# A change to a kernel

A Trainium2 kernel in Tile. Each change is traced through the code before it is run; then its result is given, and at the end why.

## The inputs

From the reference program:

~~~python
D_MODEL = 1024
BATCH = 1
SEQ = 1024
DEPTH = 1
GRID_W = 64
CTX_LEN = 256
EPS = 1e-6
DA_HEADS = 4
DA_D = 64
DA_DV = 2 * DA_D
ROPE_AXIS_DIM = DA_D // 2
ROPE_THETA = 10000.0
Q_BLOCK = 128
GDN_HEADS = 4
GDN_DK = 128
GDN_DV = 128
CONV_K = 3
CHUNK = 64
N_EXPERTS = 16
EXPERT_FF = 1024
CAP_FACTOR = 2
DA_QK = DA_HEADS * 2 * DA_D
DA_V = DA_HEADS * DA_DV
GDN_QK = GDN_HEADS * GDN_DK
GDN_V = GDN_HEADS * GDN_DV
GDN_QKV = 2 * GDN_QK + GDN_V
GDN_AB = 2 * 2 * GDN_HEADS
D_MIX = DA_V + GDN_V
IN_SPLIT_POINTS = (DA_QK, 2 * DA_QK, 2 * DA_QK + DA_V, 2 * DA_QK + DA_V + GDN_QKV, 2 * DA_QK + DA_V + GDN_QKV + GDN_V)
IN_COLS = 2 * DA_QK + DA_V + GDN_QKV + GDN_V + GDN_AB
SSM_WIDTH = D_MODEL // 2
SSM_GROUP = 16
SSM_GROUPS = SSM_WIDTH // SSM_GROUP
SSM_STATE = 64
N_HEADS = 8
HEAD_DIM = 64
ATTN_WIDTH = N_HEADS * HEAD_DIM
KV_DIM = HEAD_DIM
IDX_HEADS = 4
IDX_DIM = 64
INDEX_TOPK = 256
N_BRANCH = 2
D_FF = -(-8 * D_MODEL // (3 * 256)) * 256
RMS_EPS = 1e-6
DT_MIN = 1e-3
def setup_inputs(seed=0):
    out = dict(first_inputs(seed))
    for name, value in second_inputs(seed + 1).items():
        if name != "x":
            out[name + "_2"] = value
    return out
def setup_inputs(seed=0):
    import zlib
    import numpy as np
    out = dict(_drawn_inputs(seed))
    spreads = {}
    factors = {'b_mod': 3.756,
     'norm1_g': 3.579,
     'gdn_norm_g': 4.614,
     'lam_q1': 6.201,
     'lam_k1': 2.882,
     'lam_q2': 8.0,
     'lam_k2': 5.76,
     'da_subln_g': 4.333,
     'norm2_g': 4.183,
     'norm1_g_2': 5.786,
     'A_re_2': 64.0,
     'A_im_2': 33.184,
     'log_dt_2': 35.656,
     'B_re_2': 47.48,
     'B_im_2': 47.736,
     'C_re_2': 45.928,
     'C_im_2': 47.12,
     'b_glu_2': 48.995,
     'q_norm_g_2': 8.0,
     'k_norm_g_2': 8.0,
     'idx_k_norm_g_2': 8.0,
     'norm2_g_2': 3.576}
    for name, (base, spread) in spreads.items():
        noise = np.random.default_rng([zlib.crc32(name.encode()), seed]).standard_normal(out[name].shape)
        drawn = base * np.exp(spread * noise) if base else spread * noise
        out[name] = jnp.asarray(drawn.astype(out[name].dtype))
    for name, factor in factors.items():
        out[name] = (out[name] * factor).astype(out[name].dtype)
    return out
~~~

## The kernel

This version passes the check below. Parts that the changes do not touch are left out, as marked.

~~~python
import math
from contextlib import ExitStack
from itertools import chain
import numpy as np
import concourse.bass as bass
import concourse.tile as tile
from concourse import mybir
from concourse.masks import make_identity
F32 = mybir.dt.float32
F32R = mybir.dt.float32r
BF = mybir.dt.bfloat16
I32 = mybir.dt.int32
# ... lines 13 to 16 left out
PSUM = bass.MemoryType.PSUM
DRAM = bass.MemoryType.DRAM
D = 1024
L = 1024
LC = 256
NT = L + LC
# ... lines 23 to 25 left out
class Ctx:
    def __init__(self, tc, I, out):
        self.tc, self.nc, self.I, self.out = tc, tc.nc, I, out
        self.pjb = None
        self.sub = self.nc.vector.tensor_sub
    def pool(self, es, name, bufs=1, space=None, side=None):
        kw = {} if space is None else {"space": space}
        if side:
            kw["side"] = side
        if space is not DRAM:
            kw["reuse_waits"] = "tile"
        return es.enter_context(self.tc.tile_pool(name=name, bufs=bufs, **kw))
    def mm(self, out, lhsT, rhs, start, stop):
        self.nc.tensor.matmul(out, lhsT, rhs, start=start, stop=stop, skip_group_check=True)
    def mm3(self, out, a, b, start, stop):
        self.mm(out, a[0], b[0], start, False)
        self.mm(out, a[0], b[1], False, False)
        self.mm(out, a[1], b[0], False, stop)
# ... lines 44 to 55 left out
    def wblock(self, w, c0, n, per=4):
# ... lines 57 to 70 left out
    nc, I = K.nc, K.I
    K.ident = cst.tile([128, 128], F32, name="ident")
    make_identity(nc, K.ident)
    K.mhalf = cst.tile([128, 1], F32, name="mhalf")
    nc.vector.memset(K.mhalf, -0.5)
    K.ones = cst.tile([128, 128], F32, name="ones")
    nc.vector.memset(K.ones, 1.0)
    K.epsc = cst.tile([128, 1], F32, name="epsc")
    nc.vector.memset(K.epsc, EPS)
    K.iotap = cst.tile([128, 1], F32, name="iotap")
    nc.gpsimd.iota(K.iotap, pattern=[[0, 1]], base=0, channel_multiplier=1, allow_small_or_imprecise_dtypes=True)
    K.iota1 = cst.tile([128, 128], F32, name="iota1")
    nc.gpsimd.iota(K.iota1, pattern=[[1, 128]], base=1, channel_multiplier=0, allow_small_or_imprecise_dtypes=True)
def vectors(K, cst):
    nc, I = K.nc, K.I
    st = cst.tile([128, 128], F32, name="vecstage")
    nc.gpsimd.memset(st, 0.0)
    K.col = {}
# ... lines 89 to 93 left out
        K.col[name] = (r, n)
        r += n
    K.nrows = r
# ... lines 97 to 99 left out
        K.col[name] = (r, 1)
        r += 1
    assert r <= 128
    K.vst = st
    K.vec = cst.tile([128, 128], F32, name="vec")
def vcol(K, name, i=0, n=1):
    r, _ = K.col[name]
    return K.vec[:, r + i:r + i + n]
def stage_norm1(K, cst, hp):
    nc, I, tc = K.nc, K.I, K.tc
    K.hh = hp.tile([128, 8, NT], F32R, name="hh")
    K.hl = hp.tile([128, 8, NT], F32R, name="hl")
    with ExitStack() as s:
        wk = K.pool(s, "n1w", 2)
        ps = K.pool(s, "n1p", 4, PSUM)
# ... lines 115 to 117 left out
        K.sct = cst.tile([128, 8, 32], F32, name="sct")
        nc.gpsimd.memset(K.sct, 0.0)
        cps = ps.tile([128, 512], F32, name="tp")
        nc.tensor.transpose(cps[:, 0:16], c16, K.ident[:16, :16])
        nc.scalar.activation(K.sct[:, :, 0:2], cps[:, 0:16].rearrange("p (c k) -> p k c", c=2), AF.Silu)
        xT = wk.tile([128, 8, NT], F32, name="xT", bufs=1)
        q = ps.tile([128, 512], F32, name="modps", bufs=1)
        def mod_unit(k, h):
# ... lines 126 to 128 left out
            for i in range(2):
                j = 2 * h + i
                K.mm(q[32 * j:32 * j + 32, :], K.sct[:, k, :], w[:, i * 512:(i + 1) * 512], k == 0, k == 7)
# ... lines 132 to 141 left out
                tp = ps.tile([128, 4, 128], F32, name="tp")
# ... lines 143 to 156 left out
        vps = ps.tile([128, 512], F32, name="tp")
# ... lines 158 to 161 left out
        mt = ps.tile([128, 4, 128], F32, name="tp")
# ... lines 163 to 165 left out
        S = cst.tile([128, 2, 8], F32, name="modS")
        mv = mt.rearrange("p b (j r) -> p j b r", r=32)
        for c in (1, 0):
            nc.vector.tensor_add(md[:, c, :].rearrange("p (j b) -> p j b", b=4), mv[:, :, :, c],
                                 vcol(K, "b_mod", 0, 16).rearrange("p (j b) -> p j b", b=4))
            nc.vector.scalar_tensor_tensor(S[:, c, :], md[:, c, 8:16], 1.0, vcol(K, "norm1_g", 0, 8),
                                           op0=ALU.add, op1=ALU.mult)
        for c0, n in CHUNKS:
            c, cs = 1 if c0 == 0 else 0, slice(c0, c0 + n)
            for k in range(8):
                o = xT[:, k, cs]
                nc.vector.tensor_scalar(o, o, S[:, c, k:k + 1], md[:, c, k:k + 1], op0=ALU.mult, op1=ALU.add)
# ... lines 178 to 194 left out
def gdn_scalars(K, gs, wk, ps, w):
    nc, I = K.nc, K.I
# ... lines 197 to 203 left out
    z = wk.tile([16, NT], F32, name="abz", tag="cvraw", bufs=1)
    e = wk.tile([16, NT], F32, name="abe", tag="cva")
# ... lines 206 to 215 left out
    K.g = g
    tp = K.ga.tile([128, 512], F32, name="ga")
# ... lines 218 to 220 left out
    K.tri = []
# ... lines 222 to 228 left out
    cp = K.ga.tile([128, 512], F32, name="ga")
    G = cp[:, 0:80].rearrange("p (t c) -> p t c", c=8)
    for d in range(2):
        K.mm(cp[:, 40 * d:40 * d + 40], K.tri[d], g[:, :, 4 * d:4 * d + 4], True, True)
    K.mm(cp[:, 80:160], K.ones, g[:, :, 0:8], True, True)
    G = gs.tile([128, 2, 10, 4], F32, name="G")
    GL = gs.tile([128, 2, 10, 4], F32, name="GL")
    nc.vector.tensor_copy(G, cp[:, 0:80].rearrange("p (d t c) -> p d t c", d=2, c=4))
    nc.vector.tensor_copy(GL, cp[:, 80:160].rearrange("p (t d c) -> p d t c", d=2, c=4))
    K.nG = gs.tile([128, 2, 10, 4], F32, name="nG")
    nc.vector.tensor_scalar(K.nG, G, -1.0, None, op0=ALU.mult)
    K.nGb = gs.tile([128, 2, 10, 4], F32, name="nGb")
    for d in range(2):
        nc.vector.tensor_add(K.nGb[:, d], K.nG[:, d], g[:, :, 8 + 4 * d:12 + 4 * d])
    K.rq = gs.tile([128, 8, 4], F32, name="rq")
    K.identr = gs.tile([128, 128], F32R, name="identr")
    nc.vector.tensor_copy(K.identr, K.ident)
    K.mask = []
# ... lines 247 to 252 left out
    nc.vector.tensor_sub(kds, GL, G)
    nc.scalar.activation(kds, kds, AF.Exp)
    nc.scalar.activation(G, G, AF.Exp)
# ... lines 256 to 259 left out
    K.eG, K.glb, K.kds, K.beta = G, GL, kds, beta
def gdn_conv(K, wk, ps, w, blk, dst):
    nc = K.nc
    for h in range(4):
        raw = wk.tile([128, NT + 3], F32, name="cvraw", bufs=1)
        for z in (0, LC + 1, NT + 2):
# ... lines 266 to 273 left out
        N = NT + 1 - s
        f = blk * 4 + h
        cw = [vcol(K, "conv_w", i * 12 + f) for i in range(3)]
        a = wk.tile([128, NT + 1], F32, name="cva")
# ... lines 278 to 282 left out
        if blk:
            nc.sync.dma_start(dst[:, h, 0:LC], a[:, 0:LC])
            nc.sync.dma_start(dst[:, h, LC:NT], a[:, LC + 1:NT + 1])
        else:
            nc.sync.dma_start(dst[:, h, :], a[:, LC + 1:NT + 1])
# ... lines 288 to 294 left out
def gdn_prep(K, wk, t):
# ... lines 296 to 302 left out
    tp = K.ga.tile([128, 4, 128], F32, name="ga")
# ... lines 304 to 311 left out
    tp = K.ga.tile([128, 4, 128], F32, name="ga")
# ... lines 313 to 316 left out
    tp = K.ga.tile([128, 4, 128], F32, name="ga")
# ... lines 318 to 322 left out
    kk = K.ga.tile([128, 4, 128], F32, name="ga")
    for h in range(4):
        K.mm(kk[:, h], kt[:, h], kt[:, h], True, True)
    kks = wk.tile([128, 4, 128], F32, name="kks", bufs=2)
    nc.scalar.activation(kks, kk, AF.Copy)
    if lat:
        qt = wk.tile([128, 4, 128], F32, name="qt", bufs=2)
        nc.sync.dma_start(qt, K.qTd[:, :, (t - 2) * 128:(t - 1) * 128])
        tp = K.ga.tile([128, 4, 128], F32, name="ga")
# ... lines 332 to 335 left out
        qk = K.ga.tile([128, 4, 128], F32, name="ga")
        for h in range(4):
            K.mm(qk[:, h], kt[:, h], qt[:, h], True, True)
        qks = wk.tile([128, 4, 128], F32, name="qks", bufs=2)
        nc.scalar.activation(qks, qk, AF.Copy)
    for d in range(2):
        gr = K.ga.tile([128, 4, 128], F32, name="ga")
        for h in range(4):
            K.mm(gr[:, h], K.g[:, t, 4 * d + h:4 * d + h + 1].to_broadcast([128, 128]), K.tri[d], h == 0, True)
        if lat:
            eg = wk.tile([128, 4, 128], F32, name="eg", bufs=2)
            nc.scalar.activation(eg, gr, AF.Exp)
            nc.gpsimd.tensor_mul(eg, eg, qt)
            nc.sync.dma_start(K.Qd[d, t - 2], eg)
        K.mm(gr.rearrange("p h i -> p (h i)"), K.identr, K.mask[d], False, True)
        e1 = wk.tile([128, 4, 128], F32, name="e1", bufs=2)
        if lat:
            for h in range(4):
                nc.scalar.activation(e1[:, h], gr[:, h], AF.Exp, bias=K.nG[:, d, t, h:h + 1])
            nc.vector.tensor_mul(e1, e1, qks)
            nc.sync.dma_start(K.Qk[d, t - 2], e1)
            e1 = wk.tile([128, 4, 128], F32, name="e1", bufs=2)
        for h in range(4):
            nc.scalar.activation(e1[:, h], gr[:, h], AF.Exp, bias=K.nGb[:, d, t, h:h + 1])
        nc.vector.tensor_mul(e1, e1, kks)
        nc.sync.dma_start(K.Ad[d, t].rearrange("h j i -> j h i"), e1)
def gdn_invert(K, wk, ts):
    nc = K.nc
    nu = len(ts) * 4
    runs = [(i, t) for i, t in enumerate(ts) if i == 0 or t != ts[i - 1] + 1]
    runs = [(i, t, j - i) for (i, t), (j, _) in zip(runs, runs[1:] + [(len(ts), 0)])]
    a = wk.tile([128, 32, 32], F32, name="ia")
    if nu < 16:
        nc.gpsimd.memset(a, 0.0)
    for d in range(2):
        for b in range(4):
            c = slice(b * 32, (b + 1) * 32)
            for i, t, n in runs:
                p0 = d * 64 + b * 16 + i * 4
                nc.sync.dma_start(a[p0:p0 + n * 4], K.Ad[d, t:t + n].rearrange("t h j i -> (t h) j i")[:, c, c])
    m = wk.tile([128, 32, 32], F32, name="im")
    nc.vector.tensor_scalar(m[0:64], a[0:64], -1.0, None, op0=ALU.mult)
    nc.vector.tensor_scalar(m[64:128], a[64:128].rearrange("p j i -> p i j"), -1.0, None, op0=ALU.mult)
    x = wk.tile([128, 32, 32], F32, name="ix")
    nc.gpsimd.memset(x, 0.0)
    nc.gpsimd.memset(x.rearrange("p j i -> p (j i)")[:, 0:1024:33], 1.0)
    tmp = a
    for j in range(31, 0, -1):
        w = 32 - j
        nc.vector.tensor_mul(tmp[:, 0:j, 0:w], m[:, 0:j, j:j + 1].to_broadcast([128, j, w]),
                             x[:, j:j + 1, j:32].to_broadcast([128, j, w]))
        nc.vector.tensor_add(x[:, 0:j, j:32], x[:, 0:j, j:32], tmp[:, 0:j, 0:w])
    xt = m
    nc.vector.tensor_copy(xt, x.rearrange("p j i -> p i j"))
    for d in range(2):
        for b in range(4):
            for i, t, n in runs:
                p0 = d * 64 + b * 16 + i * 4
                for j, o in enumerate((x, xt) if d == 0 else (xt, x)):
                    nc.sync.dma_start(K.XT[d, t:t + n, j, :, b].rearrange("t h j i -> t h (j i)"),
                                      o[p0:p0 + n * 4].rearrange("p j i -> p (j i)"))
def gdn_merge(K, wk, ts, first):
    nc = K.nc
    def new(name, n=128, bufs=2):
        return wk.tile([128, 4, n], F32, name=name, bufs=bufs)
    def bank():
        return K.ga.tile([128, 4, 128], F32, name="ga")
    B = [new(f"mB{d}", bufs=1) for d in range(2)]
    X, T = [K.X[d][len(K.done) % 2] for d in range(2)], K.T
    K.done.append(ts)
    k = [new(f"mk{d}") for d in range(2)]
    Xc, Tc = [], []
    for d, t in enumerate(ts):
        c = wk.tile([128, 8, 32], F32, name=f"mc{d}", bufs=2)
        nc.sync.dma_start(c, K.XT[d, t].rearrange("x h b j i -> (b j) (x h) i"))
        Xc.append(c[:, 0:4])
        Tc.append(c[:, 4:8])
        nc.sync.dma_start(B[d], K.Ad[d, t].rearrange("h j i -> j h i"))
        nc.sync.dma_start(k[d], K.ktk[t])
        for b in range(4):
            q = slice(b * 32, (b + 1) * 32)
# ... lines 417 to 423 stand in the diff
            lo, hi = slice(b * 64, b * 64 + 32), slice(b * 64 + 32, b * 64 + 64)
            pairs.append((d, lo, hi) if d == 0 else (d, hi, lo))
    for d, F, S in pairs:
        for h in range(4):
            K.mm(pg[S, h, 0:32], B[d][F, h, S], Tc[d][F, h], True, True)
    nc.scalar.activation(G[:, :, 0:32], pg[:, :, 0:32], AF.Copy, scale=-1.0)
# ... lines 430 to 439 stand in the diff
    for d, F, S in pairs:
        for h in range(4):
            K.mm(pg[S, h, 0:64], B[d][F, h, S], T[d][F, h, F], True, True)
    G = new("mG", 64)
    nc.scalar.activation(G, pg[:, :, 0:64], AF.Copy, scale=-1.0)
    for d, F, S in pairs:
        for h in range(4):
            K.mm(px[F, h, 0:64], G[S, h, :], X[d][S, h, S], True, True)
    for d, F, S in pairs:
        nc.vector.tensor_copy(X[d][F, :, S], px[F, :, 0:64])
    W = []
    for d, t in enumerate(ts):
        if first:
            W.append(None)
            continue
        bk, wt = new("bk"), new(f"wt{d}")
        nc.gpsimd.tensor_mul(bk, k[d], bc4(K.eG[:, d, t, :]))
        pw = bank()
        for h in range(4):
            K.mm(pw[:, h], bk[:, h], X[d][:, h], True, True)
        nc.scalar.activation(wt, pw, AF.Copy, scale=-1.0)
        W.append(wt)
    return list(zip(X, W, k))
def gdn_step(K, wk, t, d, first, X, wt, k):
    nc = K.nc
    lat = t >= 2
    last = (t == 9) if d == 0 else (t == 2)
    v = wk.tile([128, 4, 128], F32, name="sv", bufs=2)
    nc.sync.dma_start(v, K.vtk[t])
    if lat:
        qd = wk.tile([128, 4, 128], F32, name="sqd", bufs=2)
        aq = wk.tile([128, 4, 128], F32, name="saq", bufs=2)
        nc.sync.dma_start(qd, K.Qd[d, t - 2])
        nc.sync.dma_start(aq, K.Qk[d, t - 2])
    S = K.S[d]
    pu = K.ga.tile([128, 4, 128], F32, name="ga")
    for h in range(4):
        K.mm(pu[:, h], X[:, h], v[:, h], h == 0, S is None)
    if S is not None:
        for h in range(4):
            K.mm(pu[:, h], wt[:, h], S[:, h], False, True)
    u = wk.tile([128, 4, 128], F32, name="u", bufs=2)
    nc.vector.tensor_mul(u, pu, bc4(K.beta[:, d, t, :]))
    if not last:
        kd = wk.tile([128, 4, 128], F32, name="kd")
        nc.gpsimd.tensor_mul(kd, k, bc4(K.kds[:, d, t, :]))
        pS = K.ga.tile([128, 4, 128], F32, name="ga")
        for h in range(4):
            K.mm(pS[:, h], kd[:, h], u[:, h], True, True)
        S2 = wk.tile([128, 4, 128], F32, name=f"S{d}")
        if S is None:
            nc.scalar.activation(S2, pS, AF.Copy)
        else:
            tS = wk.tile([128, 4, 128], F32, name="tS")
            nc.gpsimd.tensor_mul(tS, S, bc4(K.glb[:, d, t, :]))
            nc.vector.tensor_add(S2, tS, pS)
        K.S[d] = S2
    if lat:
        po = K.ga.tile([128, 4, 128], F32, name="ga")
        for h in range(4):
            K.mm(po[:, h], qd[:, h], S[:, h], h == 0, False)
        for h in range(4):
            K.mm(po[:, h], aq[:, h], u[:, h], False, True)
        if first:
            o = wk.tile([128, 4, 128], F32, name="ogs")
            nc.scalar.activation(o, po, AF.Copy)
            nc.sync.dma_start(K.ogd[t - 2], o)
        else:
            gdn_out(K, wk, t - 2, po)
def gdn_out(K, wk, t, po):
    nc = K.nc
    o = wk.tile([128, 4, 128], F32, name="ogl")
    nc.sync.dma_start(o, K.ogd[t])
    nc.vector.tensor_add(o, o, po)
    sg = wk.tile([128, 4, 128], F32, name="gsg")
    nc.sync.dma_start(sg, K.sgd[t])
    ss = sumsq4(K, wk, o, "gss")
    q = wk.tile([128, 3, 4], F32, name="grs")
    nc.vector.tensor_mul(q[:, 0], K.rq[:, t], K.rq[:, t])
    nc.vector.tensor_mul(q[:, 0], q[:, 0], ss)
    K.rstd(wk, q[:, 1], q[:, 0], 4, 1, 1.0 / 128 / 128)
    nc.vector.scalar_tensor_tensor(q[:, 2], K.rq[:, t], 128.0 ** -0.5, q[:, 1], op0=ALU.mult, op1=ALU.mult)
    nc.gpsimd.tensor_mul(sg, sg, bc4(q[:, 2]))
    nc.vector.tensor_mul(sg, sg, o)
    tp = K.ga.tile([128, 4, 128], F32, name="ga")
    for h in range(4):
        nc.tensor.transpose(tp[:, h], sg[:, h], K.ident)
    y = wk.tile([128, 4, 128], F32, name="gy")
    nc.scalar.activation(y, tp, AF.Copy)
    nc.sync.dma_start(K.yTd[:, 4:8, t * 128:(t + 1) * 128], y)
SHUF = [(i + 16) % 32 for i in range(32)]
def da_proj_qk(K, wk, ps, w, h, dst, ctx):
    nc = K.nc
    b = 0 if ctx else LC
    for c0, n in (CHUNKS if ctx else LAT):
        q = proj_T(K, ps, w, h * 128, 128, c0, n)
        r = wk.tile([128, 512], F32, name="ra")
        nc.scalar.activation(r[:, :n], q[:, :n], AF.Copy)
        if c0:
            p = c0 - LC
            sh = wk.tile([128, 512], F32, name="rb", bufs=1)
            nc.vector.stream_shuffle(sh, r, SHUF)
            nc.gpsimd.tensor_mul(sh, sh, K.sin[:, p:p + n])
            nc.vector.tensor_mul(r, r, K.cos[:, p:p + n])
            nc.vector.tensor_add(r, r, sh)
        nc.sync.dma_start(dst[h][:, c0 - b:c0 - b + n], r[:, :n])
def da_lambda(K, wk, ps):
    nc, I = K.nc, K.I
    lm = wk.tile([1, 4, 64], F32, name="lm", bufs=1)
    for i, nm in enumerate(("lam_q1", "lam_k1", "lam_q2", "lam_k2")):
        nc.sync.dma_start(lm[:, i, :], I[nm])
    pr = wk.tile([1, 2, 64], F32, name="lpr", bufs=1)
    nc.vector.tensor_mul(pr, lm[:, 0:4:2, :], lm[:, 1:4:2, :])
    s = wk.tile([1, 2], F32, name="lsum")
    nc.vector.reduce_sum(s, pr, axis=AX.X)
    nc.scalar.activation(s, s, AF.Exp)
    r = wk.tile([1, 1], F32, name="lres")
    nc.vector.tensor_sub(r, s[:, 1:2], s[:, 0:1])
    nc.vector.tensor_scalar(r, r, -0.2, None, op0=ALU.add)
    p = ps.tile([128, 512], F32, name="pj")
    K.mm(p[:, 0:1], K.ones[0:1, :], r, True, True)
# ... lines 561 to 568 stand in the diff
    nc.sync.dma_start(v, K.vd[:, h * 128:(h + 1) * 128].rearrange("(t p) e -> p t e", p=128))
    lo, hi = slice(0, 64), slice(64, 128)
    Q, KS = [], []
    kl = hd.tile([128, NT], F32R, name="da_kl")
    for i, (a, b) in enumerate(((lo, hi), (hi, lo))):
        qs = hd.tile([128, L], F32R, name=f"da_qs{i}")
        nc.scalar.activation(qs[a], q[a], AF.Copy, scale=-0.125)
        nc.vector.scalar_tensor_tensor(qs[b], q[a], -0.125, qs[a].bitcast(F32), op0=ALU.mult, op1=ALU.subtract)
        ks = hd.tile([128, NT], F32R, name=f"da_ks{i}")
        nc.scalar.activation(ks[a], k[a], AF.Copy)
        nc.scalar.activation(ks[b], k[a], AF.Copy)
        (nc.gpsimd if h else nc.vector).tensor_sub(kl[a], k[a], ks[a].bitcast(F32))
        Q.append(qs)
        KS.append(ks)
    return Q, KS, kl, v
def da_unit(K, wk, ps, hd, qb, o):
    nc = K.nc
    Q, KS, kl, v = hd
    qs = slice(qb * 128, (qb + 1) * 128)
    cs = [(c, min(512, NT - c)) for c in range(0, NT, 512)]
    st = wk.tile([128, 4, 2, 3], F32, name="dst")
    mn, ls, sc, l2 = (st[:, i] for i in range(4))
    t = wk.tile([128, 4, 2], F32, name="dsu")
# ... lines 592 to 598 stand in the diff
            K.mm(p[:, :n], Q[i][half, qs], kl[half, c0:c0 + n], False, True)
            nc.vector.tensor_reduce(mn[:, i, j:j + 1], p[:, :n], axis=AX.X, op=ALU.min)
            nc.scalar.activation(e[:, c0:c0 + n], p[:, :n], AF.Exp, bias=mn[:, i, j:j + 1], scale=-1.0,
                                 accum_out=ls[:, i, j:j + 1])
        E.append(e)
    nc.vector.tensor_reduce(t[:, 0], mn, axis=AX.X, op=ALU.min)
    for i in range(2):
        nc.scalar.activation(sc[:, i], mn[:, i], AF.Exp, scale=-1.0, bias=t[:, 0, i:i + 1])
    nc.vector.tensor_mul(l2, ls, sc)
    nc.vector.reduce_sum(t[:, 1], l2, axis=AX.X)
    nc.vector.reciprocal(t[:, 2], t[:, 1])
    nc.vector.tensor_mul(t[:, 2, 1:2], t[:, 2, 1:2], K.nlam)
    nc.vector.tensor_mul(sc, sc, t[:, 2].unsqueeze(2).to_broadcast([128, 2, 3]))
    for j, (c0, n) in enumerate(cs):
        e0, e1 = E[0][:, c0:c0 + n], E[1][:, c0:c0 + n]
        nc.gpsimd.tensor_mul(e1, e1, sc[:, 1, j:j + 1].to_broadcast([128, n]))
        nc.vector.scalar_tensor_tensor(e0, e0, sc[:, 0, j:j + 1], e1, op0=ALU.mult, op1=ALU.add)
# ... lines 616 to 622 stand in the diff
    po = ps.tile([128, 128], F32, name="po", bufs=1)
    for k in range(10):
        K.mm(po, at[:, k], v[:, k], k == 0, k == 9)
    ss = wk.tile([128, 2], F32, name="oss")
    jk = wk.tile([128, 128], F32, name="osq")
    nc.scalar.activation(jk, po, AF.Square, accum_out=ss[:, 0:1])
    K.rstd(wk, ss[:, 1:2], ss[:, 0:1], 1, 1, 1.0 / 128)
# ... lines 630 to 636 stand in the diff
    nc.vector.tensor_copy(y, tp)
    nc.sync.dma_start(K.yTd[:, h, g * 512:(g + 1) * 512], y.rearrange("p j q -> p (j q)"))
GAB = 3
def wcols(K, w, c0):
    return K.wblock(w, c0, 512, per=2)
def gate_proj(K, wk, ps, w):
    nc = K.nc
    gn = wk.tile([128, 128], F32, name="gn", bufs=1)
    nc.sync.dma_start(gn, K.I["gdn_norm_g"].to_broadcast([128, 128]))
    nc.gpsimd.tensor_scalar(gn, gn, 0.5, None, op0=ALU.mult)
    for t in range(8):
        q = proj_N(K, ps, w, t + 2, 512).rearrange("p (h e) -> p h e", e=128)
        g = wk.tile([128, 4, 128], F32, name="ra")
        nc.scalar.activation(g, q, AF.Tanh, scale=0.5)
        nc.vector.scalar_tensor_tensor(g, g, 1.0, q, op0=ALU.add, op1=ALU.mult)
        nc.gpsimd.tensor_mul(g, g, gn.unsqueeze(1).to_broadcast([128, 4, 128]))
        nc.sync.dma_start(K.sgd[t], g)
def v_proj(K, wk, ps, w):
    nc = K.nc
    for t in range(10):
        q = proj_N(K, ps, w, t, 512)
        o = wk.tile([128, 512], F32, name="ra")
        nc.scalar.activation(o, q, AF.Copy)
        nc.sync.dma_start(K.vd[t * 128:(t + 1) * 128, :], o)
def stage_mixer(K, cst, dr):
    nc, I, tc = K.nc, K.I, K.tc
    K.kTd = dr.tile([128, 4, NT], F32, name="kTd")
    K.vTd = dr.tile([128, 4, NT], F32, name="vTd")
    K.qTd = dr.tile([128, 4, L], F32, name="qTd")
    K.ktk = dr.tile([10, 128, 4, 128], F32, name="ktk")
    K.vtk = dr.tile([10, 128, 4, 128], F32, name="vtk")
    K.Ad = dr.tile([2, 10, 4, 128, 128], F32, name="Ad")
    K.XT = dr.tile([2, 10, 2, 4, 4, 32, 32], F32, name="XT")
    K.Qd = dr.tile([2, 8, 128, 4, 128], F32, name="Qd")
    K.Qk = dr.tile([2, 8, 128, 4, 128], F32, name="Qk")
    K.qrd = dr.tile([4, 128, L], F32, name="qrd")
    K.krd = dr.tile([4, 128, NT], F32, name="krd")
    K.vd = dr.tile([NT, 512], F32, name="vd")
    K.sgd = dr.tile([8, 128, 4, 128], F32, name="sgd")
    K.ogd = dr.tile([8, 128, 4, 128], F32, name="ogd")
    K.rowd = dr.tile([1, 4096], F32, name="rowd")
    K.yTd = dr.tile([128, 8, L], F32, name="yTd")
    K.nlam = cst.tile([128, 1], F32, name="nlam")
    K.dagr = cst.tile([128, 128], F32, name="dagr")
    nc.sync.dma_start(K.dagr, I["da_subln_g"].to_broadcast([128, 128]))
    nc.vector.tensor_scalar(K.dagr, K.dagr, 0.8, None, op0=ALU.mult)
    with ExitStack() as s0:
        gs = K.pool(s0, "gs", 1)
        sp = s0.enter_context(ExitStack())
        K.ga = K.pool(sp, "gap", GAB, PSUM)
        sr = s0.enter_context(ExitStack())
        with ExitStack() as s1:
            K.wraw = K.pool(s1, "wraw", 2)
            K.wh = K.pool(s1, "wh", 5)
            hp = K.pool(s1, "hp", 1)
            stage_norm1(K, cst, hp)
            ps = K.pool(s1, "pjp", 7 - GAB, PSUM)
            win = I["w_in"][0]
            with ExitStack() as s2:
                wk = K.pool(s2, "cvw", 2)
                da_lambda(K, wk, ps)
                gdn_scalars(K, gs, wk, ps, K.wblock(win, 3584, 16))
                K.sub = nc.gpsimd.tensor_sub
                w = wcols(K, win, 2048)
                ap = K.pool(s2, "macc", 2)
                sw = K.pool(s2, "s5w", 1)
                for i in range(4):
                    mod_row(K, ap, ps, i)
                s5_prep(K, cst, dr, sw, K.ga)
                gdn_conv(K, wk, ps, w, 1, K.kTd)
                gdn_conv(K, wk, ps, wcols(K, win, 1536), 0, K.qTd)
                gdn_conv(K, wk, ps, wcols(K, win, 2560), 2, K.vTd)
            K.sub = nc.vector.tensor_sub
            wk = K.pool(sr, "gw", 1, side="right")
            for ts in ((0, 1), (2, 3, 8, 9), (4, 5, 6, 7)):
# ... lines 712 to 717 stand in the diff
            nc.sync.dma_start(K.cos, I["rope_cos"])
            nc.sync.dma_start(K.sin, I["rope_sin"])
            gate_proj(K, wk, ps, wcols(K, win, 3072))
            w = wcols(K, win, 0)
            for h in range(4):
                da_proj_qk(K, wk, ps, w, h, K.qrd, False)
            w = wcols(K, win, 512)
            for h in range(4):
# ... lines 726 to 734 stand in the diff
            K.done = []
            K.X = [[gk.tile([128, 4, 128], F32, name=f"mX{d}{i}") for i in range(2)] for d in range(2)]
            K.T = [gk.tile([128, 4, 128], F32, name=f"mT{d}") for d in range(2)]
            for t in (*K.X[0], *K.X[1], *K.T):
                nc.gpsimd.memset(t, 0.0)
            o0 = list(range(10))
            o1 = [1, 0] + list(range(9, 1, -1))
            seen = set()
            nxt = gdn_merge(K, gk, (o0[0], o1[0]), True)
            for s in range(10):
                cur = nxt
                if s < 9:
                    nxt = gdn_merge(K, gk, (o0[s + 1], o1[s + 1]), False)
# ... lines 748 to 754 stand in the diff
                for g in range(2):
                    o = wk.tile([128, 4, 128], F32, name="o_sb")
                    for j in range(4):
                        da_unit(K, wk, ps, hd, 4 * g + j, o[:, j])
                    da_out(K, wk, ps, h, g, o)
def mod_row(K, ap, ps, i):
    nc, I = K.nc, K.I
    V = nc.vector
    for c0 in range(1024 * (i + 2), 1024 * (i + 3), 512):
        acc = ap.tile([128, 512], F32, name="macc", bufs=1)
        for k in range(8):
            w = ap.tile([128, 512], F32, name="mw")
            nc.sync.dma_start(w, I["w_mod"][0, k * 128:(k + 1) * 128, c0:c0 + 512])
            if k == 0:
                V.tensor_scalar(acc, w, K.sct[:, k, 0:1], None, op0=ALU.mult)
            else:
                V.scalar_tensor_tensor(acc, w, K.sct[:, k, 0:1], acc, op0=ALU.mult, op1=ALU.add)
        q = ps.tile([128, 512], F32, name="mr", bufs=1)
        K.mm(q[0:1], K.ones[:, 0:1], acc, True, True)
        b = ap.tile([1, 512], F32, name="bm", tag="mw")
        nc.sync.dma_start(b, I["b_mod"][:, c0:c0 + 512])
        V.tensor_add(acc[0:1], q[0:1], b)
        if i == 2:
            b = ap.tile([1, 512], F32, name="bm", tag="mw")
            nc.sync.dma_start(b, I["norm2_g"][:, c0 - 4096:c0 - 3584])
            V.scalar_tensor_tensor(acc[0:1], acc[0:1], 1.0, b, op0=ALU.add, op1=ALU.mult)
        nc.sync.dma_start(K.rowd[:, c0 - 2048:c0 - 1536], acc[0:1])
def load_rows(K, rp):
    K.gt1, K.sh2, K.g2, K.gt2 = rows = [rp.tile([128, 1024], F32, name=f"modrow{i}") for i in range(4)]
    for i, r in enumerate(rows):
        K.nc.sync.dma_start(r, K.rowd[:, i * 1024:(i + 1) * 1024].to_broadcast([128, 1024]))
def stage_wout(K, bp, dr):
    nc, I = K.nc, K.I
    K.xacc = dr.tile([L, D], F32, name="xacc")
    K.h2d = dr.tile([L, D], F32, name="h2d")
    K.aff = bp.tile([128, 8, 16], F32, name="aff")
    K.slot = bp.tile([128, 8, 16], F32, name="slot")
    K.aux = bp.tile([128, 8, 16, 5], BF, name="aux")
    with ExitStack() as s:
        ps = K.pool(s, "wop", 2, PSUM)
        wk = K.pool(s, "wow", 2)
        wr = wk.tile([128, 8, 16], F32, name="wr", bufs=1)
        nc.sync.dma_start(wr, I["w_router"][0].rearrange("(k p) e -> p k e", p=128))
        w = [K.wblock(I["w_out"][0], c * 512, 512, per=2) for c in range(2)]
        def router():
            wg = wk.tile([128, 8, 16], F32, name="wg", bufs=1)
            st = wk.tile([16, 128], F32, name="lt")
            nc.sync.dma_start(st, K.rowd[:, 1024:3072].rearrange("a (r c) -> (a r) c", c=128))
            tp = ps.tile([128, 4, 128], F32, name="tp")
            nc.tensor.transpose(tp[:, 0, 0:16], st, K.ident[:16, :16])
            sg = wk.tile([128, 16], F32, name="sg", bufs=1)
            nc.vector.tensor_scalar(sg, tp[:, 0, 0:16], -1.0, None, op0=ALU.mult)
            lg = ps.tile([128, 512], F32, name="lg", bufs=4)
            for k in range(8):
                nc.vector.tensor_scalar(wg[:, k], wr[:, k], sg[:, 8 + k:9 + k], None, op0=ALU.mult)
                K.mm(lg[:, 0:16], sg[:, k:k + 1].to_broadcast([128, 128]), wr[:, k], k == 0, k == 7)
            br = wk.tile([128, 16], F32, name="br", bufs=1)
            nc.vector.tensor_copy(br, lg[:, 0:16])
            return wg, br
        rt = Top(K, wk)
        def products(t):
            ts = slice(t * 128, (t + 1) * 128)
            y = wk.tile([128, 8, 128], F32, name="y")
            nc.sync.dma_start(y, K.yTd[:, :, ts])
            yh = wk.tile([128, 8, 128], F32R, name="yh")
            nc.scalar.activation(yh, y, AF.Copy)
            yl = wk.tile([128, 8, 128], F32R, name="yl")
            nc.gpsimd.tensor_sub(yl, y, yh.bitcast(F32))
            x = wk.tile([128, D], F32, name="xr", bufs=3)
            nc.sync.dma_start(x, I["x"][0, ts])
            xn = wk.tile([128, D], F32, name="xn", bufs=3)
            for c in range(2):
                cs = slice(c * 512, (c + 1) * 512)
                q = ps.tile([128, 512], F32, name="pj")
                for k in range(8):
                    K.mm3(q, (yh[:, k], yl[:, k]), (w[c][0][k], w[c][1][k]), k == 0, k == 7)
                nc.vector.tensor_mul(xn[:, cs], q, K.gt1[:, cs])
                (nc.vector if t == 7 else nc.gpsimd).tensor_add(xn[:, cs], xn[:, cs], x[:, cs])
            return x, xn
        def tail(t, x, xn):
# ... lines 835 to 840 left out
                tp = ps.tile([128, 4, 128], F32, name="tp")
# ... lines 842 to 845 left out
            for k in range(8):
                K.mm(lg[:16, 0:128], wg[:, k, :], hT[:, k], k == 0, k == 7)
# ... lines 848 to 885 left out
        self.V, self.P, self.wk, self.c = K.nc.vector, K.nc.gpsimd, wk, None
    def put(self, t, a):
        self.one = t >= 4
# ... lines 889 to 938 left out
        return self.wk.tile([16, 128], F32, name="tc")
def route(K, wk, ps, low):
# ... lines 941 to 943 left out
    def bank():
        return ps.tile([128, 512], F32, name="lg", bufs=4)
    def upto(dst, src, stop):
        for j in range(8):
            K.mm(dst[:, 16 * j:128], (trib if j == 0 else oneb), src[:, 0:8 - j], j == 0, stop and j == 7)
# ... lines 949 to 954 left out
    tp = bank()
# ... lines 956 to 958 left out
    T = th.unsqueeze(1).to_broadcast(sh)
    gt, eq = (wk.tile(sh, BF, name=n, bufs=1) for n in ("rgt", "req"))
    V.tensor_tensor(gt, K.aff, T, op=ALU.is_gt)
    V.tensor_tensor(eq, K.aff, T, op=ALU.is_equal)
# ... lines 963 to 965 left out
    c = bank()
    cv = c[:, 0:128].rearrange("p (t e) -> p t e", e=16)
    upto(c, eq, False)
    K.mm(c[:, 0:128], oneb, n.unsqueeze(1).to_broadcast(sh), False, True)
    V.scalar_tensor_tensor(eq, cv, 128.0, eq, op0=ALU.is_le, op1=ALU.mult)
    V.tensor_add(gt, gt, eq)
    c = bank()
    upto(c, gt, True)
    V.tensor_mul(K.slot, c[:, 0:128].rearrange("p (t e) -> p t e", e=16), gt)
def stage_moe(K, bp):
    nc, I = K.nc, K.I
    with ExitStack() as s:
        K.wraw = K.pool(s, "mraw", 6)
        K.wh = K.pool(s, "mwh", 4)
        wk = K.pool(s, "mow", 2)
        ps = K.pool(s, "mop", 2, PSUM)
        idx, gate = {}, {}
        XG = {}
        def pick(e):
# ... lines 985 to 987 left out
            p = ps.tile([128, 4, 128], F32, name="tp").rearrange("p a b -> p (a b)")
            for t in range(8):
                K.mm(p[:, 0:5], oh[:, t], K.aux[:, t, e, :], t == 0, t == 7)
# ... lines 991 to 1004 left out
        def matmul(w, e, xh, xl, tag, between=None):
            q = [ps.tile([128, 512], F32, name=tag, bufs=2) for _ in range(2)]
            for k0 in range(0, 8, 2):
                K.sub = nc.gpsimd.tensor_sub if e == 0 and tag == "pg" else nc.vector.tensor_sub
# ... lines 1009 to 1021 left out
                tp = ps.tile([128, 4, 128], F32, name="tp")
# ... lines 1023 to 1026 left out
        def gated(e, between=None):
            pg = matmul(I["w_gate"], e, *xt[e], "pg", between)
            hid = wk.tile([128, D], F32, name="hid")
            for c in range(2):
                nc.scalar.activation(hid[:, c * 512:(c + 1) * 512], pg[c], AF.Silu)
# ... lines 1032 to 1041 left out
        for e in range(16):
# ... lines 1043 to 1052 left out
            py = matmul(I["w_down"], e, *ht, "py")
            ye = wk.tile([128, D], F32, name="ye", bufs=1)
            for c in range(2):
                cs = slice(c * 512, (c + 1) * 512)
                nc.vector.scalar_tensor_tensor(ye[:, cs], py[c], gate[e], K.gt2[:, cs], op0=ALU.mult, op1=ALU.mult)
# ... lines 1058 to 1060 left out
def s5_prep(K, cst, dr, wk, ps):
    nc, I = K.nc, K.I
    V, P = nc.vector, nc.gpsimd
    K.s5i = dr.tile([32, 128, 128], F32, name="s5i")
    K.s5o = dr.tile([32, 128, 128], F32, name="s5o")
    K.s5p = dr.tile([32, 64, 256], F32, name="s5p")
    K.s5k = dr.tile([32, 32, 240], F32, name="s5k")
    K.rho = cst.tile([128, 32], F32, name="rho")
    def T(name, n=1):
        return wk.tile([128, 32], F32, name="s5" + name) if n == 1 else wk.tile([128, n, 32], F32, name="s5" + name)
# ... lines 1071 to 1074 left out
    ldt = T("dt")
    nc.sync.dma_start(ldt, I["log_dt_2"].to_broadcast([128, 32]))
    t1 = T("t1")
# ... lines 1078 to 1082 left out
    def expm1(name, z, one):
        k, r, o, p2 = T("ek"), T("er"), T(name), wk.tile([128, 32], I32, name="s5ei")
# ... lines 1085 to 1095 left out
    A = T("A", 2)
    tp = ps.tile([128, 4, 128], F32, name="ga")
# ... lines 1098 to 1101 left out
    z, x = T("z"), T("x")
    V.tensor_mul(z, ar, dt)
    V.tensor_mul(x, ai, dt)
    den = T("den")
# ... lines 1106 to 1109 left out
    n = T("n")
# ... lines 1111 to 1114 left out
    y, y2, s, cm = T("y"), T("y2"), T("s"), T("cm")
# ... lines 1116 to 1126 left out
    pr, pi = T("pr", 9), T("pi", 9)
    V.memset(pr[:, 0], 1.0)
    V.memset(pi[:, 0], 0.0)
    mag, co = T("mag"), T("co")
# ... lines 1131 to 1134 left out
    u, v = T("u", 4), T("v", 4)
    for k in (1, 2, 4):
# ... lines 1137 to 1141 left out
        u, v = T("u", 4), T("v", 4)
# ... lines 1143 to 1145 left out
        u, v = T("u", 4), T("v", 4)
# ... lines 1147 to 1149 left out
    nr, cr, ci = T("nr"), T("cr"), T("ci")
# ... lines 1151 to 1173 left out
    for nm, m in (("b", 16), ("a", 8)):
        tc_, ts_ = T("c" + nm, m), T("s" + nm, m)
# ... lines 1176 to 1178 left out
        while k < m:
            V.tensor_scalar(co, cm, 1.0, None, op0=ALU.add)
            C = co.unsqueeze(1).to_broadcast([128, k, 32])
            S = s.unsqueeze(1).to_broadcast([128, k, 32])
# ... lines 1183 to 1185 left out
            P.tensor_mul(v[:, :k], ts_[:, :k], S)
# ... lines 1187 to 1190 left out
            P.tensor_mul(v[:, :k], tc_[:, :k], S)
# ... lines 1192 to 1223 left out
    for i in range(2):
        tp = ps.tile([128, 4, 128], F32, name="ga")
# ... lines 1226 to 1241 left out
    G = 4
    for q0 in range(0, 32, G):
        gs = slice(q0, q0 + G)
        def outer(E, name, n, m, a, b, c, d, op):
            sh = [128, G, n, m]
            o, w = wk.tile(sh, F32, name=name), wk.tile(sh, F32, name="s5w", tag="s5w" + ("v" if E is V else "p"))
            E.tensor_mul(o, a.to_broadcast(sh), b.to_broadcast(sh))
            E.tensor_mul(w, c.to_broadcast(sh), d.to_broadcast(sh))
            E.tensor_tensor(o, o, w, op=op)
            return o
        def ga(t, n0, n):
            return t[:, n0:n0 + n, gs].rearrange("p t g -> p g t")
        e3, e2 = (lambda t: t.unsqueeze(3)), (lambda t: t.unsqueeze(2))
        f = outer(V, "s5f", 8, 16, e3(ga(pr, 0, 8)), e2(bb[:, gs]), e3(ga(pi, 0, 8)), e2(jb[:, gs]), ALU.add)
        co_ = outer(V, "s5c", 9, 16, e3(ga(pr, 0, 9)), e2(cv[:, 0, gs]), e3(ga(pi, 0, 9)), e2(cv[:, 1, gs]), ALU.subtract)
        A_, B_ = [ga(t, 0, 4) for t in (ca, sa)], [ga(t, 0, 16) for t in (cb, sb)]
# ... lines 1258 to 1264 left out
        wi = wk.tile([128, G, 128], F32, name="s5wi")
        tp = ps.tile([128, 4, 128], F32, name="ga")
        for g in range(G):
# ... lines 1268 to 1271 left out
        kp = ps.tile([128, 4, 128], F32, name="ga")
        for g in range(G):
            K.mm(kp[32 * g:32 * g + 32, 0], bb[:, q0 + g:q0 + g + 2].rearrange("p g q -> p (g q)"),
# ... lines 1275 to 1279 left out
def s5_unit(K, wk, ps, i, y):
# ... lines 1281 to 1286 left out
    T = [128, 4, 128]
    g0 = 4 * i
    gs = slice(g0, g0 + 4)
    wi, wo, u, m = (wk.tile(T, F32, name="s5" + n, bufs=2) for n in ("wi", "wo", "u", "m"))
# ... lines 1291 to 1299 left out
    e = ps.tile([128, 512], F32, name="tp").rearrange("p (g c) -> p g c", g=4)
    for g in range(4):
        K.mm(e[:, g], wi[:, g], u[:, g], g == 0, True)
    a, r, z, c = (wk.tile(T, F32, name="s5" + n) for n in "arzc")
# ... lines 1304 to 1316 left out
    yp = ps.tile([128, 512], F32, name="tp").rearrange("p (g c) -> p g c", g=4)
    for g in range(4):
        K.mm(yp[:, g], m[:, g], u[:, g], g == 0, False)
    for g in range(4):
        K.mm(yp[:, g], wo[:, g], s[:, g, 0:128], False, True)
# ... lines 1322 to 1328 left out
def stage_norm2(K, hp, ps):
    nc, I = K.nc, K.I
    K.hh = hp.tile([128, 8, L], F32R, name="hh")
    K.hl = hp.tile([128, 8, L], F32R, name="hl")
    K.rs1 = K.cst.tile([128, 8], F32, name="rs1")
    with ExitStack() as s:
        wk = K.pool(s, "n2w", 2, side="right")
# ... lines 1336 to 1357 left out
                tp = ps.tile([128, 4, 128], F32, name="tp")
# ... lines 1359 to 1368 left out
def idx_tile(K, wk, ps, w, t):
# ... lines 1370 to 1387 left out
    tp = ps.tile([128, 4, 128], F32, name="tp")
# ... lines 1389 to 1401 left out
    for hd in range(4):
        pr, par = hd // 2, hd % 2
# ... lines 1404 to 1407 left out
        if hd == 0:
            nc.vector.tensor_scalar(acc, r[:, :n], wi[:, 0:1], None, op0=ALU.mult)
        else:
            nc.vector.scalar_tensor_tensor(acc, r[:, :n], wi[:, hd:hd + 1], acc, op0=ALU.mult, op1=ALU.add)
    nc.gpsimd.affine_select(out=acc[:, n - 128:n], in_=acc[:, n - 128:n], pattern=[[-1, 128]], compare_op=ALU.is_ge,
                            fill=MASKED, base=0, channel_multiplier=1)
def scores(K, lg, q, half, kh, kl, n):
    n2 = 0 if n <= 512 else max(256, n - 512)
    o = 512 - (n - n2) if n2 else 0
    for c0, m in ((0, n - n2), (n - n2, n2)):
        if m:
            c, k = slice(o + c0, o + c0 + m), slice(c0, c0 + m)
            K.mm(lg[:, c], q, kh[:, k], True, False)
            K.mm(lg[:, c], q[half], kl[half, k], False, True)
# ... lines 1422 to 1431 left out
    tp = ps.tile([128, 4, 128], F32, name="tp")
# ... lines 1433 to 1435 left out
    nc.scalar.activation(qt, tp, AF.Copy, scale=vcol(K, "q_norm_g_2"))
    nc.sync.dma_start(K.qsd[t], qt)
class Chain:
    def __init__(self, K, wk, b, by_sign):
        self.K, self.wk, self.b, self.by_sign = K, wk, b, by_sign
# ... lines 1441 to 1444 left out
        return self.wk.tile([128, 1], dt, name="b" + name + ("a" if self.by_sign else "v"))
# ... lines 1446 to 1475 left out
    def finish(self):
# ... lines 1477 to 1498 left out
        T = self.cand.bitcast(F32)
        gt, need = self.t("g"), self.t("w")
        self.count_gt(T, gt)
        V.tensor_scalar(need, gt, -1.0, 256.0, op0=ALU.mult, op1=ALU.add)
        return T, need
# ... lines 1504 to 1509 left out
def select(K, wk, blocks):
# ... lines 1511 to 1515 left out
    for ch in chains:
        T, need = ch.finish()
        n, x = ch.n, ch.x
        e = wk.tile([128, 1024], BF, name="se", bufs=1)
        V.tensor_scalar(e[:, :n], x, T, None, op0=ALU.is_equal)
# ... lines 1521 to 1523 left out
        V.scalar_tensor_tensor(e[:, :n], x, T, e[:, :n], op0=ALU.is_gt, op1=ALU.add)
        V.tensor_scalar(K.M[ch.b], e[:, :n], -NEG, NEG, op0=ALU.mult, op1=ALU.add)
def attend(K, wk, ps, b):
# ... lines 1527 to 1532 left out
    for hp in range(2):
        po = ps.tile([128, 2, 2, 128], F32, name="po", bufs=1)
        for pp in range(2):
            p = 2 * hp + pp
            st = wk.tile([128, 8], F32, name="ast")
            S = []
            for par in range(2):
# ... lines 1540 to 1552 left out
                S.append(s)
            for k0 in range(0, b + 1, 2):
                kn = min(2, b + 1 - k0)
                tp = ps.tile([128, 2, 2, 128], F32, name="tp")
                for k in range(kn):
                    for par in range(2):
                        nc.tensor.transpose(tp[:, k, par], S[par][:, (k0 + k) * 128:(k0 + k + 1) * 128], K.ident)
# ... lines 1560 to 1562 left out
                for k in range(kn):
                    kt = k0 + k
                    K.mm(po[:, pp], K.V[:, kt], h[:, k], kt == 0 and pp == 0, False)
                    K.mm(po[LO, pp], K.V[:, kt, 0:64], l[:, k], False, kt == b)
# ... lines 1567 to 1582 left out
def gate_tile(K, wk, ps, f):
    nc = K.nc
    w = hcols(K, 1476 + f * 128, 128)
    o = wk.tile([128, L], F32, name="uo")
# ... lines 1587 to 1590 left out
def stage_attn(K, dr):
    nc = K.nc
    K.qsd = dr.tile([8, 128, 4, 128], F32, name="qsd")
    K.uTd = dr.tile([512, 8, 128], F32, name="uTd")
    K.sgt = dr.tile([16, 128, L], F32, name="sgt")
    K.yatd = dr.tile([128, 4, L], F32, name="yatd")
    K.ysd = dr.tile([512, 8, 128], F32, name="ysd")
    with ExitStack() as s:
# ... lines 1599 to 1601 left out
        K.kh = kp.tile([128, L], F32R, name="kh")
        K.kl = kp.tile([128, L], F32R, name="kl")
        K.V = kp.tile([128, 8, 128], F32R, name="V")
        with ExitStack() as s1:
            K.wraw = K.pool(s1, "w2r", 2)
            K.wh = K.pool(s1, "w2h", 4)
            wi = hcols(K, 1024, 452)
            ps = K.pool(s1, "b2p", 2, PSUM)
            ip = K.pool(s1, "ikp", 1)
            wk = K.pool(s1, "idw", 2)
            stage_norm2(K, hp, ps)
            mp = K.pool(s, "mskp", 1, side="right")
            mk = mp.tile([128, 36 * 128], BF, name="madd")
            sel = K.pool(sx, "sel", 2, side="right")
            x = sel.tile([128, 33 * 128], F32, name="isc", bufs=1)
            K.ones_row = sel.tile([128, L], BF, name="onesr", bufs=1)
# ... lines 1618 to 1621 left out
            K.ih = ip.tile([128, L], F32R, name="ih")
            K.il = ip.tile([128, L], F32R, name="il")
# ... lines 1624 to 1628 left out
        K.sub = nc.gpsimd.tensor_sub
        K.wraw = K.pool(s, "w3r", 2)
        K.wh = K.pool(s, "w3h", 2)
        ps = K.pool(s, "b3p", 2, PSUM)
        K.pjb = 1
        fk = K.pool(s, "fil", 2)
        wk = K.pool(s, "atw", 2)
# ... lines 1636 to 1645 left out
        sx.close()
        sw = K.pool(s, "s5w", 1, side="right")
# ... lines 1648 to 1656 left out
    K.pjb = None
    K.sub = nc.vector.tensor_sub
def load_split(K, wk, h, l, src):
    r = wk.tile([128, L], F32, name="lds", tag="ma")
    K.nc.sync.dma_start(r, src)
    K.split(h, l, r)
def branch(K, wk, ps, w, y, gate, first, put):
    nc = K.nc
    for f0 in range(0, 8, 2):
        hs, ls = K.wblock(w, f0 * 128, 256)
        for f in range(f0, f0 + 2):
            g = wk.tile([128, L], F32, name="gt")
# ... lines 1669 to 1671 left out
            if first is not None:
                a = wk.tile([128, L], F32, name="ma")
# ... lines 1674 to 1686 left out
    nc, I = K.nc, K.I
# ... lines 1688 to 1709 left out
def stage_merge(K, big, dr):
    nc, I = K.nc, K.I
    mad = dr.tile([8, 128, L], F32, name="mad")
    with ExitStack() as s:
        K.wraw = K.pool(s, "w4r", 2)
        K.wh = K.pool(s, "w4h", 4)
        wk = K.pool(s, "mgw", 2)
        ps = K.pool(s, "mgp", 2, PSUM)
        ya = big.tile([128, 2, 4, L], F32R, name="A")
# ... lines 1719 to 1722 left out
        yh = yp.tile([128, 4, L], F32R, name="yh")
        yl = yp.tile([128, 4, L], F32R, name="yl")
        with ExitStack() as s1:
            glu(K, K.pool(s1, "glw", 2), ps, K.ysd, yh, yl)
        A = big.tile([128, 8, L], F32R, name="A")
        B = big.tile([128, 8, L], F32R, name="B")
        branch(K, wk, ps, I["w_proj_ssm_2"][0], (yh, yl), 0, mad, (A, B))
    return A, B
def stage_out2(K, A, B, dr):
    nc, I = K.nc, K.I
    K.x2d = dr.tile([L, D], F32, name="x2d")
    with ExitStack() as s:
        K.wraw = K.pool(s, "w5r", 2)
        K.wh = K.pool(s, "w5h", 8)
        wk = K.pool(s, "o2w", 2)
        ps = K.pool(s, "o2p", 2, PSUM)
# ... lines 1739 to 1761 left out
                tp = ps.tile([128, 4, 128], F32, name="tp")
# ... lines 1763 to 1766 left out
def stage_ffn(K, big, A, B, out):
    nc, I = K.nc, K.I
    with ExitStack() as s:
        hp = K.pool(s, "hidp", 1)
        K.wraw = K.pool(s, "w6r", 2)
        K.wh = K.pool(s, "w6h", 3)
        wk = K.pool(s, "ffw", 2)
        ps = K.pool(s, "ffp", 8, PSUM)
        hid = hp.tile([128, FF, L], F32, name="hid")
# ... lines 1776 to 1789 left out
        h = big.tile([128, 8, L], F32R, name="A")
        l = big.tile([128, 8, L], F32R, name="B")
# ... lines 1792 to 1815 left out
def run_all(tc, I, out):
    K = Ctx(tc, I, out)
    with ExitStack() as es:
# ... lines 1819 to 1821 left out
        with ExitStack() as s:
            stage_mixer(K, cst, dr)
            load_rows(K, K.pool(s, "rows", 1, side="right"))
            bp = K.pool(s, "bp", 1)
            with ExitStack() as s1:
                K.wraw = K.pool(s1, "wraw2", 3)
                K.wh = K.pool(s1, "wh2", 8)
# ... lines 1829 to 1832 left out
def rope_tables():
# ... lines 1834 to 1836 left out
    c, s = np.zeros((128, L), f), np.zeros((128, L), f)
# ... lines 1838 to 1870 left out
~~~

## The check

Each version is built for the chip and then run in the instruction-level simulator with its race detector on. The run must end, and the outputs must be finite and agree with the reference within bounds. A version can fail by a data race, a semaphore race, a deadlock, NaN or inf, wrong values, a read of memory that it has not written, or a refusal by the build. The simulator fills memory that was never written with NaN and refuses most reads of bytes that still belong to an earlier tile. Tile gives a tile its slot at its first write; tiles of one tag take their slots in the order in which the code first writes them, while other ready work may be reordered; a deadlock over slots is found when the kernel is built.

## Change 1, to the kernel above

~~~diff
--- before.py
+++ after.py
@@ -417,7 +417,7 @@
             nc.vector.tensor_copy(X[d][q, :, q], Xc[d][q])
             nc.vector.tensor_copy(T[d][q, :, q], Tc[d][q])
     G = new("mG", 64)
-    pg, px, py = bank(), bank(), bank()
+    pg, px = bank(), bank()
     pairs = []
     for d in range(2):
         for b in range(2):
@@ -430,10 +430,10 @@
     for d, F, S in pairs:
         for h in range(4):
             K.mm(px[F, h, 0:32], G[S, h, 0:32], Xc[d][S, h], True, True)
-            K.mm(py[S, h, 0:32], Xc[d][S, h], G[S, h, 0:32], True, True)
+            K.mm(px[S, h, 0:32], Xc[d][S, h], G[S, h, 0:32], True, True)
     for d, F, S in pairs:
         nc.scalar.activation(X[d][F, :, S], px[F, :, 0:32], AF.Copy)
-        nc.vector.tensor_copy(T[d][S, :, F], py[S, :, 0:32])
+        nc.vector.tensor_copy(T[d][S, :, F], px[S, :, 0:32])
     pg, px = bank(), bank()
     lo, hi = slice(0, 64), slice(64, 128)
     pairs = [(0, lo, hi), (1, hi, lo)]
@@ -561,8 +561,8 @@
     nc.vector.tensor_copy(K.nlam, p[:, 0:1])
 def da_load(K, hd, wk, h):
     nc = K.nc
-    q = wk.tile([128, L], F32, name="E0")
-    k = wk.tile([128, NT], F32, name="E1")
+    q = wk.tile([128, L], F32, name="E0", bufs=3)
+    k = wk.tile([128, NT], F32, name="E1", bufs=3)
     nc.sync.dma_start(q, K.qrd[h])
     nc.sync.dma_start(k, K.krd[h])
     v = hd.tile([128, 10, 128], F32, name="da_v")
@@ -592,7 +592,7 @@
     E = []
     for i in range(2):
         half = slice(0, 64) if i == 0 else slice(64, 128)
-        e = wk.tile([128, NT], F32, name=f"E{i}")
+        e = wk.tile([128, NT], F32, name=f"E{i}", bufs=3)
         for j, (c0, n) in enumerate(cs):
             p = ps.tile([128, 512], F32, name="sc", bufs=3)
             K.mm(p[:, :n], Q[i][:, qs], KS[i][:, c0:c0 + n], True, False)
@@ -616,7 +616,7 @@
     at = wk.tile([128, 10, 128], F32, name="at")
     for k0 in range(0, 10, 4):
         n = min(4, 10 - k0)
-        tp = ps.tile([128, 4, 128], F32, name="atp", bufs=1)
+        tp = ps.tile([128, 4, 128], F32, name="atp", bufs=2)
         for j in range(n):
             nc.tensor.transpose(tp[:, j], E[0][:, (k0 + j) * 128:(k0 + j + 1) * 128], K.ident)
         nc.scalar.activation(at[:, k0:k0 + n], tp[:, :n], AF.Copy)
@@ -630,7 +630,7 @@
     nc.vector.scalar_tensor_tensor(o, po, ss[:, 1:2], K.dagr, op0=ALU.mult, op1=ALU.mult)
 def da_out(K, wk, ps, h, g, o):
     nc = K.nc
-    tp = ps.tile([128, 4, 128], F32, name="atp", bufs=1)
+    tp = ps.tile([128, 4, 128], F32, name="atp", bufs=2)
     for j in range(4):
         nc.tensor.transpose(tp[:, j], o[:, j], K.ident)
     y = wk.tile([128, 4, 128], F32, name="dy")
@@ -712,6 +712,7 @@
                 for t in ts:
                     gdn_prep(K, wk, t)
                 gdn_invert(K, wk, ts)
+            sr.close()
             wk = K.pool(s1, "dpw", 2)
             K.cos = wk.tile([128, L], F32, name="cos", bufs=1)
             K.sin = wk.tile([128, L], F32, name="sin", bufs=1)
@@ -726,9 +727,11 @@
                 da_proj_qk(K, wk, ps, w, h, K.krd, True)
             v_proj(K, wk, ps, wcols(K, win, 1024))
         with ExitStack() as s1:
+            sp.close()
+            K.ga = K.pool(s1, "gap", 2, PSUM)
             gk = K.pool(s1, "sw", 1)
             ps = K.pool(s1, "dap", 1, PSUM)
-            hdp = K.pool(s1, "hd", 1)
+            hdp = K.pool(s1, "hd", 2, side="right")
             wk = K.pool(s1, "daw", 2)
             hd = da_load(K, hdp, wk, 0)
             K.S = [None, None]
@@ -748,7 +751,6 @@
                 for d, t in ((0, o0[s]), (1, o1[s])):
                     gdn_step(K, gk, t, d, t not in seen, *cur[d])
                     seen.add(t)
-            sr.close()
             for h in range(4):
                 if h:
                     hd = da_load(K, hdp, wk, h)
~~~

### Trace

1. The hunks in order.
- `gdn_merge`, first bank set: `pg, px, py` becomes `pg, px`, one `ga` bank fewer.
- `gdn_merge`, 32-level products: the second matmul and the copy into `T` move from `py[S, h, 0:32]` to `px[S, h, 0:32]`.
- `da_load`, `da_unit`: tags `E0`, `E1` go from 2 to 3 buffers of at most 5120 B.
- `da_unit`, `da_out`: `atp` goes from 1 to 2 banks.
- `stage_mixer`: `sr.close()` (pool `gw`) moves up to just after the prep/invert loop.
- `stage_mixer`: `sp.close()` drops the 3-bank `gap`; a new `gap` has 2 banks. `hd` gets 2 buffers on the right side.
- `stage_mixer`: the old `sr.close()` goes.

2. `px` at the 32 level. The pair list comes from `pairs.append((d, lo, hi) if d == 0 else (d, hi, lo))`, with `lo = b*64..b*64+32` and `hi` the next 32. With quadrants q0 to q3 the list, as (d, F, S), is (0,q0,q1), (0,q2,q3), (1,q1,q0), (1,q3,q2). Do the F and S outputs stay apart once they share a bank?

Run the matmul loop:
- (0,q0,q1): `px[F]` writes q0 and `px[S]` writes q1, columns 0:32 of each head.
- (0,q2,q3): q2 and q3, same columns.
- (1,q1,q0): `px[F]` writes q1 and `px[S]` writes q0, same columns of every head.
- (1,q3,q2): q3 and q2 again.

Every byte is written twice. Within one pair F and S are disjoint, but S of direction 0 is F of direction 1, and the reverse. The old `py` kept the two apart.

3. Do the copies of direction 0 come before direction 1 writes? They stand in a second `for d, F, S in pairs:` loop, after all matmuls of the first. Tile keeps the dependencies of the program as traced: the copy from `px[q0]` follows the last write to it. The tile is one and the same, so no renaming separates the results. All matmuls pass `start=True`, and the Trainium skill's PSUM page says such a matmul overwrites its own elements, so nothing is added either.

4. Values then read:
- `X[0][q0, :, q1]` should hold direction 0's `G^T Xc`. It gets q0 as last written: direction 1's `Xc[1][q0]^T G[q0]`.
- `T[0][q1, :, q0]` gets direction 1's `px[F]` product in q1.
- The b = 1 pair does the same with q2 and q3.
- For d = 1, q1 and q0 hold its own products, as they were written last, so direction 1 is right.

So in each of the ten merges both 32-level off-diagonal blocks of direction 0 hold another chunk direction's data. The first merge has ts = (0, 1), a middle one (5, 6), the last (9, 2); the pair list does not depend on ts. The bad `X[0]` and `T[0]` feed the 64 level through `T[d][F, h, F]` and `X[d][S, h, S]`, then `pw` and `pu` in `gdn_step`. The state `S0` is carried over ten chunks and `po` goes into `ogd` and `yTd`. The data are finite products, not unwritten bytes.

5. Is the double write also a race? The writers of q1 are row tile q1 (d = 0) and row tile q0 (d = 1), both TensorE. The PSUM page says two TensorE writes from different row tiles into one bank × quadrant at the same time raise a collision. Here 15 or more matmuls lie between the first q1 write of d = 0 and the first of d = 1; the closest two are d = 0, b = 0, h = 3 and d = 1, b = 0, h = 0, with the eight of (0,q2,q3) between. The TensorE page states that matmuls start and end in program order. A collision report is therefore possible but not certain; the overwrite holds on every schedule.

6. Two `ga` banks: can slots lock? In merge the first writes go pg, px, pg, px, pw, pw. The second `pg` takes the slot freed by the `Copy` into `G`; the second `px` waits for the copies out of the first, which need only matmuls already issued. In `gdn_step` the order is pu, pS, po. `S2` has one buffer, so `nc.vector.tensor_add(S2, tS, pS)` must wait until `po` has read the old `S`. That wait holds pS, while `po` takes the slot of `pu`, freed by the product into `u`. No cycle arises: po needs pu's release only. In `gdn_out`, `po` is freed by the add into `o` before `tp` is needed.

7. PSUM count of the last scope: gap 2, `sc` 3, `atp` 2, `po` 1, making 8 of 8 banks. The `pjp` pool belongs to the earlier `s1` and is closed; `sp.close()` frees three banks before the new pool asks for two. The fit is exact.

8. SBUF: `hd` is 28672 B per buffer (four tiles of 5120, two of 4096), 57344 for two. `daw` is 30720 + 10240 + 8192 plus about 1.5 KiB, near 50 KiB. Printed `sw` tiles come to about 75 KiB. Together near 180 KiB; `cst` and `gs` tiles look like 12 to 15 KiB beyond that. Some lines are left out, so the total cannot be closed exactly, but the printed part leaves more than 5 KiB below about 208 KiB.

9. Earlier `sr.close()`: `gw` tiles serve `gdn_prep` and `gdn_invert` only. Later work reads `K.XT`, `K.Ad`, `K.ktk`, `K.vtk`, `K.Qd`, `K.Qk`, all `dr` tiles, and `K.rq`, a `gs` tile, so no closed tile is read in the printed lines. Reuse of its bytes by `hd` on the right goes through Tile's tile-level waits (`kw["reuse_waits"] = "tile"`).

10. `E0`/`E1` with three buffers: all four allocations under these tags give `bufs=3`, and both `atp` sites say 2. The extra slots only loosen waits.

11. Weighing. The certain fault is the overlap in `px`: direction 0's blocks are replaced before they are copied, on every schedule, with no missing wait needed. A row-tile collision on the same bytes is the weaker possibility, since program order separates the writes. The space total is the least likely trouble. The forecast is finite but wrong output through the direction 0 recurrence.

Verdict before the run: it gives wrong values (chance of passing: 3 in 100).

### Result

The version failed with a data race.

~~~text
PsumBankConflict: PSUM bank conflict (core 0): PE WRITE(ga_5423) and the earlier PE WRITE(ga_5423) both use PSUM bank 1, partitions 32-63, and nothing orders them: the earlier instruction is PE instruction #2320 and engine PE is only synchronized with PE instructions through #2307. PSUM collision: two Tensor Engine matmuls from different row tiles (stationary operands at SBUF partitions 32 and 0, tiling mode 32x32) write the same PSUM bank quadrant (partitions 32-63 and 32-63) without ordering. The PE array runs different row tiles of one tiling mode concurrently; on trn2 this is NRT error 1004 (PSUM_COLLISION) at 4 or more fp32 columns per matmul and silently wrong sums at 1-2 columns.
Prior Instruction I-5448 :  PE Matmult out=[dt.float32@ga_5423_set+16768:[[512, 32], [1, 32]]] in=[dt.float32@mG_5421_set+8384:[[256, 32], [1, 32]], dt.float32@mc0_5397_set+8288:[[256, 32], [1, 32]]] start_tensor_calc=True stop_tensor_calc=True tile_size=(32, 32) tile_position=(32, 32) 
Current Instruction I-5457 :  PE Matmult out=[dt.float32@ga_5423_set+16384:[[512, 32], [1, 32]]] in=[dt.float32@mc1_5409_set:[[256, 32], [1, 32]], dt.float32@mG_5421_set:[[256, 32], [1, 32]]] start_tensor_calc=True stop_tensor_calc=True tile_size=(32, 32) tile_position=(0, 32) 
~~~

## Trying a fix

Step 5 found it: ga_5423 is the shared px. I-5448 is direction 0's px[S] product, row tile 32; I-5457 is direction 1's px[F], row tile 0; both write partitions 32-63. Distinct columns would leave one bank, so the S products need py back.

~~~diff
--- before.py
+++ after.py
@@ -418,5 +418,5 @@
             nc.vector.tensor_copy(T[d][q, :, q], Tc[d][q])
     G = new("mG", 64)
-    pg, px = bank(), bank()
+    pg, px, py = bank(), bank(), bank()
     pairs = []
     for d in range(2):
@@ -431,8 +431,8 @@
         for h in range(4):
             K.mm(px[F, h, 0:32], G[S, h, 0:32], Xc[d][S, h], True, True)
-            K.mm(px[S, h, 0:32], Xc[d][S, h], G[S, h, 0:32], True, True)
+            K.mm(py[S, h, 0:32], Xc[d][S, h], G[S, h, 0:32], True, True)
     for d, F, S in pairs:
         nc.scalar.activation(X[d][F, :, S], px[F, :, 0:32], AF.Copy)
-        nc.vector.tensor_copy(T[d][S, :, F], px[S, :, 0:32])
+        nc.vector.tensor_copy(T[d][S, :, F], py[S, :, 0:32])
     pg, px = bank(), bank()
     lo, hi = slice(0, 64), slice(64, 128)
~~~

Each quadrant of px and of py then has one row tile and one set of products. The new risk is three tiles over two ga slots: py can take pg's slot once G is copied, and the second pg takes px's after its copies, so no cycle appears. PSUM stays at 8 banks and SBUF is unchanged. A later fault hidden by the early stop remains possible. Chance of passing: 87 in 100.

The patched version passed the check.

The run confirms that with `py` back no two row tiles meet unordered, and that two `ga` slots hold the three tiles; the patched version was not run on a chip. The patch cures the fault and the overwrite. It gives up only the merging of `py` into `px`. The try's "need `py` back" is too strong: one bank could also serve if the copies of direction 0 were traced before the matmuls of direction 1, since those matmuls would then wait on another engine; that was not run. The `py` product needs `G`, so waiting for `pg`'s slot adds no order. Two-bank `gap` and the other hunks stay, none tested alone. The 64-level loop already has one row tile per quadrant.

## Why change 1 failed

The deciding rule is in the message and on the PSUM page of the Trainium skill: different row tiles may not access one bank × quadrant at the same time, and software must order them. Between two TensorE instructions Tile gives queue order only. Before the change `py` protected these lines: in each bank a quadrant had one row tile.

A chip is harmed: direction 0's products are overwritten before they are copied, whatever the timing. Whether this pair collides in time was not run.

The trace in hindsight. Step 5 found this very pair, then it was set aside: "program order separates the writes" (step 11), because "matmuls start and end in program order". Ordered starts and ends do not stop two row tiles from overlapping; the TensorE page shows such tiles running concurrently a few nanoseconds apart. The printed loop has no other engine between the two writes. The checker asks for an ordering, so the eight matmuls between do not avert the report, and it comes before any output is compared. Step 5's "possible but not certain" and step 11's ranking of the collision below wrong values were therefore false for this check.

Step 5 also miscounted: 14 matmuls, not "15 or more", lie between the first q1 write of d = 0 and the first of d = 1.

The overwrite in steps 2 to 4 is real by the code, though not reached in the failing run.

To carry over. When a change merges two PSUM tiles written by matmuls that use only some rows of the array (32×32 or 64×64 tiles, say), list for each bank and quadrant the start partition of every writer's operands. Two different row tiles of one tiling mode there need an ordering beyond the TensorE queue, even at disjoint columns.
